# A change to a kernel

A Trainium2 kernel in raw Bass. Each change is traced through the code before it is run; then its result is given, and at the end why.

## The inputs

From the reference program:

~~~python
D_MODEL = 1024
BATCH = 1
SEQ = 256
DEPTH = 1
HEAD_DIM = 128
DSA_HEADS = 4
MOBA_HEADS = 4
IDX_HEADS = 8
IDX_DIM = 64
DSA_TOPK_MAX = 256
MOBA_BLOCK = 256
MOBA_TOPK = 3
D_FF = -(-8 * D_MODEL // 768) * 256
ROPE_THETA = 10000.0
EPS = 1e-6
NEG = -1e30
DSA_Q_BLOCK = 128
MOBA_Q_BLOCK = 32
DSA_W = DSA_HEADS * HEAD_DIM
MOBA_W = MOBA_HEADS * HEAD_DIM
IN_SIZES = (DSA_W, DSA_W, DSA_W, IDX_HEADS * IDX_DIM, IDX_DIM, IDX_HEADS,
            MOBA_W, MOBA_W, MOBA_W, D_MODEL, D_MODEL)
IN_W = sum(IN_SIZES)
N_MOD = 6
DEPTH_2 = 2
N_A_LAYERS = DEPTH_2 // 2
N_B_LAYERS = DEPTH_2 - N_A_LAYERS
D_FF_2 = 2816
CONV_WIDTH = 3
N_HEADS = 16
HEAD_DIM_2 = D_MODEL // N_HEADS
N_KV_GROUPS = 4
HEADS_PER_GROUP = N_HEADS // N_KV_GROUPS
CMP_BLOCK = 32
CMP_STRIDE = 16
CMP_HIDDEN = 4 * HEAD_DIM_2
SEL_BLOCK = 64
N_SELECT = 16
WINDOW = 512
N_BRANCH = 3
N_KV_SLOTS = 6
QUERY_CHUNK = 32
FORCE_SCORE = 1e9
MASK_SCORE = -1e30
_drawn_inputs = setup_inputs
def setup_inputs(seed=0):
    out = dict(first_inputs(seed))
    for name, value in second_inputs(seed + 1).items():
        if name != "x":
            out[name + "_2"] = value
    return out
def setup_inputs(seed=0):
    import zlib
    import numpy as np
    out = dict(_drawn_inputs(seed))
    spreads = {}
    factors = {'g_mix_norm': 3.996,
     'g_ffn_norm': 2.802,
     'g_q_dsa': 8.0,
     'g_k_dsa': 8.0,
     'g_q_moba': 8.0,
     'g_k_moba': 8.0,
     'ffn_norm_2': 4.331,
     'kv_norm_2': 8.0,
     'cmp_pos_2': 3.219,
     'cmp_b1_2': 61.434,
     'k_norm_2': 8.0,
     'q_norm_2': 8.0}
    for name, (base, spread) in spreads.items():
        noise = np.random.default_rng([zlib.crc32(name.encode()), seed]).standard_normal(out[name].shape)
        drawn = base * np.exp(spread * noise) if base else spread * noise
        out[name] = __import__('jax').numpy.asarray(drawn.astype(out[name].dtype))
    for name, factor in factors.items():
        out[name] = (out[name] * factor).astype(out[name].dtype)
    return out
~~~

## The kernel

This version passes the check below. Parts that the changes do not touch are left out, as marked.

~~~python
from contextlib import ExitStack
import numpy as np
import concourse.bass as bass
from concourse import mybir
ALU = mybir.AluOpType
ACT = mybir.ActivationFunctionType
F32 = mybir.dt.float32
F32R = mybir.dt.float32r
AX = mybir.AxisListType
P = 128
T = 256
TT = T // P
D = 1024
KT = D // P
FF = 2816
GC = 256
NJ = FF // GC
UNIT = 2048
RING = 3
EARLY = 5
HD = 128
NH = 4
IH, ID = 8, 64
TOPK = 64
NQ, DH, NG = 16, 64, 4
CB, CS = 32, 16
NC = (T - CB) // CS + 1
EPS = 1e-6
NEG = -1e30
TAKEN = -3e38
HI_SCALE = (IH ** -0.5) * (ID ** -0.5)
C_ID, C_ONE, C_COSH, C_SINH = 0, 128, 256, 512
C_COSI, C_SINI, C_MASK, C_CM, C_CV, C_END = 768, 896, 1024, 1280, 1312, 1344
def constant_table():
    t = np.zeros((P, C_END), np.float32)
    t[:, C_ID:C_ID + P] = np.eye(P, dtype=np.float32)
    t[:, C_ONE:C_ONE + P] = 1.0
    for dim, at_cos, at_sin in ((HD, C_COSH, C_SINH), (ID, C_COSI, C_SINI)):
# ... lines 39 to 53 left out
def make_plan():
    plan, units = [], []
    def add(kind, **a):
        item = dict(a, kind=kind)
        plan.append(item)
        return item
    def lin(stage, chunk, parts, extra=(), before_evac=()):
        for part in range(parts):
            add("lin", stage=stage, chunk=chunk, part=part, parts=parts, unit=len(units))
            units.append((stage, chunk, part))
            for e in extra[part:part + 1]:
                for a in e:
                    plan.extend(a)
        plan.extend(before_evac)
        add("evac", stage=stage, chunk=chunk)
    def tgroup(stage, n, **a):
        return [dict(a, kind="tp", stage=stage, g=g) for g in range(n)]
    def mods(m):
        add("mod", m=m, half=0)
        add("mod", m=m, half=1)
        add("tp", stage="mod", g=m)
    def ffn(f, stage, norm, last=False):
        add("ffn", f=f, stage=stage, norm=norm, last=last, unit=len(units))
        for j in range(NJ + 1):
            if j < NJ:
                units.extend([(stage, j, 0), (stage, j, 1)])
            if j > 0:
                units.append((stage + "_d", j - 1, 0))
    def norm(n, plain):
        if plain:
            plan.extend(tgroup("norm", 4, norm=n))
            add("square")
        else:
            add("square")
            add("scale_x", norm=n)
            plan.extend(tgroup("normf", 4, norm=n))
    def attention(items, slots):
        steps = []
        for i in range(len(items) + 2):
            s = []
            if i < len(items):
                s += [dict(items[i], kind="qk"), dict(items[i], kind="sm")]
            if 1 <= i <= len(items):
                s.append(dict(items[i - 1], kind="tp", stage="p", g=0))
            if i >= 2:
                s.append(dict(items[i - 2], kind="pv"))
            steps.append(s)
        return [steps[k * len(steps) // slots:(k + 1) * len(steps) // slots] for k in range(slots)]
    def part(stage, chunk, number, parts, after=(), inside=()):
        subs = len(inside) if inside else 1
        for q in range(subs):
            add("lin", stage=stage, chunk=chunk, part=number, parts=parts, unit=len(units), sub=q, subs=subs)
            if inside:
                plan.extend(inside[q])
        units.append((stage, chunk, number))
        for a in after:
            plan.extend(a)
        add("then split", unit=len(units) - 1)
    def evac(stage, chunk=0):
        return [dict(kind="evac", stage=stage, chunk=chunk)]
    def mod(m, half):
        return [dict(kind="mod", m=m, half=half)]
    def mod_sum(m):
        return [dict(kind="tp", stage="mod", g=m)]
    def topk(tt, piece):
        return [dict(kind="topk", tt=tt, piece=piece)]
    def spread(steps, parts):
        n = 4 * parts
        quarters = [sum(steps[k * len(steps) // n:(k + 1) * len(steps) // n], []) for k in range(n)]
        return [quarters[4 * p_:4 * p_ + 4] for p_ in range(parts)]
    index = [[[dict(kind="ix", tt=tt, pair=pr)] for pr in range(4)] for tt in range(TT)]
    add("init")
    for m in range(2):
        mods(m)
    add("square")
    mods(2)
    add("scale_x", norm=0)
    mods(3)
    add("mod_a", norm=0)
    add("then split", unit=-RING)
    plan.extend(tgroup("normf", 2, norm=0))
    add("then split", unit=1 - RING)
    plan.extend(tgroup("normf", 4, norm=0)[2:])
    part("ki", 0, 0, 1)
    part("qi", 0, 0, 2, [evac("ki"), mod(4, 0)])
    part("qi", 0, 1, 2, [tgroup("ki", 1), mod(4, 1)])
    part("qb", 0, 0, 2, [evac("qi"), mod_sum(4), mod(5, 0)])
    part("qb", 0, 1, 2, [tgroup("qi", 2), mod(5, 1)])
    part("kb", 0, 0, 2, [evac("qb"), mod_sum(5)])
    part("kb", 0, 1, 2, [tgroup("qb", 2), mod(6, 0)], index[0])
    part("vb", 0, 0, 2, [evac("kb"), mod(6, 1)])
# ... lines 145 to 195 left out
    plan.extend([dict(kind="tp", stage="kvt", g=g, c=2) for g in range(2)])
# ... lines 197 to 200 left out
        plan.append(dict(kind="tp", stage="hc", g=0, c=s))
        add("cmp", s=s)
    plan.append(dict(kind="tp", stage="kc", g=0))
# ... lines 204 to 210 left out
        plan.append(dict(kind="tp", stage="pc", g=0, c=tt, tt=tt))
# ... lines 212 to 221 left out
    def split(upto):
        nonlocal s
        while s <= upto and s < len(units):
            full.append(dict(kind="split", unit=s))
            s += 1
    for item in plan:
# ... lines 228 to 237 left out
        if item["kind"] == "ffn":
            n = 3 * NJ
            item["have"] = s
            s = min(item["unit"] + n + RING, len(units))
    count = {}
    def number(key, n=1):
        count[key] = count.get(key, 0) + n
        return count[key] - n
    raw = []
    unit_raw, pair_after, pi_of = {}, {}, {}
    last_p = None
    for item in full:
        k = item["kind"]
        item["n"] = number("kind " + k)
        if k == "split":
            unit_raw[item["unit"]] = len(raw)
            raw.append(("unit", item["unit"]))
        if k == "mod":
            item["raw"] = len(raw)
            item["by"] = "pool" if item["m"] >= 4 else "dve"
            item["of"] = number("mod by " + item["by"])
            raw.append(("mod", item["m"], item["half"], item["by"], item["of"]))
        if k == "lin" and item["part"] == 0 and item.get("sub", 0) == 0:
            pi_of[item["stage"], item["chunk"]] = item["pi"] = number("pi")
            item["pair_before"] = count.get(f"pair{item['pi'] % 2}", 0)
        elif k in ("lin", "evac"):
            item["pi"] = pi_of[item["stage"], item["chunk"]]
        if k == "evac":
            st = item["stage"]
            if st not in ("out1", "co", "wo"):
                pair_after[item["pi"]] = number(f"pair{item['pi'] % 2}") + 1
            if st in ("qi", "qb", "kb", "qa", "ka"):
# ... lines 270 to 293 left out
    find, made = {}, {}
    for item in full:
        k, st = item["kind"], item.get("stage")
        if k == "tp":
            key = item["it"] if st == "p" else (item["c"], item["g"]) if "c" in item else item["g"]
            find["tg", st, key] = item["tg"]
            if st in ("norm", "normf", "o", "merged", "on", "cb"):
                made = dict(made, **{str(2 * item["g"] + q): item["tg"] for q in range(2)})
        if k == "lin":
            find["pi", st, item["chunk"]] = item["pi"]
            find["unit", st, item["chunk"]] = item["unit"]
        if k == "glu":
            find["glu tg"] = item["tg"]
        if k == "mod":
            find["mod", item["m"]] = item["by"], item["of"]
        if k in ("lin", "ffn", "glu"):
            item["need"] = made
    freed = [("raw_done", r[1] + 1) if r[0] == "unit" else ("mod_used_" + r[3], r[4] + 1) for r in raw]
    return full, units, raw, unit_raw, find, pair_after, freed
def turn(r):
    return (r - EARLY) // RING + 1
PAIRED = ("norm", "normf", "o", "merged", "on")
def two_block_program(nc, A, out):
    plan, units, raws, unit_raw, find, pair_after, freed = make_plan()
    def rows(w):
        return w.rearrange("(k p) n -> p k n", p=P)
    w_mod, w_in = rows(A["w_mod"][0]), rows(A["w_in"][0])
    gate_up = [rows(A["w_gate_up"][0])] + [rows(A["ffn_w_gate_up_2"][l, i]) for l in range(2) for i in range(2)]
# ... lines 322 to 326 left out
        stage, c, part = units[u]
        ks = slice(4 * part, 4 * part + 4)
        if stage in in_at:
# ... lines 330 to 333 left out
        if stage in plain:
# ... lines 335 to 350 left out
    with ExitStack() as ctx:
        def sb(name, shape, dt=F32):
            return ctx.enter_context(nc.sbuf_tensor(name, [P, *shape], dt))
        sems = {}
        def sem(name):
            if name not in sems:
                sems[name] = ctx.enter_context(nc.semaphore(name))
            return sems[name]
        raw = sb("raw_ring", [RING, UNIT])
# ... lines 360 to 368 left out
        const = sb("const", [C_END])
# ... lines 370 to 372 left out
        rows1 = sb("rows1", [P])
        rows2 = sb("rows2", [P])
        cols1 = sb("cols1", [P])
        cols2 = sb("cols2", [56])
        c_act = sb("c_act", [KT])
# ... lines 378 to 383 left out
        half = sb("half", [16])
# ... lines 385 to 392 left out
        used = [0]
        def carve(*shape):
            n = int(np.prod(shape))
            v = arena[:, used[0]:used[0] + n]
            used[0] += n
            assert used[0] <= arena_size, (used[0], arena_size)
            if len(shape) == 1:
                return v
            names = "abcd"[:len(shape)]
            return v.rearrange(f"p ({' '.join(names)}) -> p {' '.join(names)}",
                               **{k: s for k, s in zip(names[1:], shape[1:])})
        s_s = carve(2, T)
        p_s = carve(2, T)
        pt_s = carve(2, T)
        base = used[0]
        gains = carve(4, HD)
        tab_c, tab_s = carve(TT, HD), carve(TT, HD)
        early_at = [used[0]]
        q_t, k_t = carve(NH, T), carve(NH, T)
        early_at.append(used[0])
        v_s = carve(TT, 512)
        qi_t = carve(4, T)
        ki_t = carve(T)
        o1 = carve(TT, D)
        early_at += [used[0], used[0] + UNIT]
        sig = carve(TT, 2, D)
        gt = carve(2, D)
        b_row = arena[:, 0:D]
        acc = carve(2, 512)
        pq = carve(TT, 512)
        early_at.append(used[0])
        ro = carve(TT, 512)
        score = carve(TT, T)
        mask_d = carve(TT, T)
        kiw = carve(TT, 72)
        kid = carve(TT, P)
        wi = carve(TT, IH)
        rl = carve(2, T)
        early = [v.rearrange("p (k n) -> p k n", k=4) for v in
                 (arena[:, at:at + UNIT] for at in early_at)]
        hf = pq
        rope_a, rope_b = glu_s[:, :, :].rearrange("p a b -> p (a b)"), glu_a[:, :, :].rearrange("p a b -> p (a b)")
        print("block 1 arena", used[0], arena_size)
        used[0] = base
# ... lines 437 to 440 left out
        used[0] = base
# ... lines 442 to 468 left out
        ident = const[:, C_ID:C_ID + P]
        ones = const[:, C_ONE:C_ONE + P]
        bank = [ctx.enter_context(nc.psum_tensor(f"bank{b}", [P, 512], F32)) for b in range(8)]
        def mask_of(item):
            if item["b"] == "dsa":
                return mask_d[:, item["tt"], 0:P * (item["tt"] + 1)]
            return const[:, C_MASK + P * (1 - item["tt"]):C_MASK + 2 * P]
        def wait_group(eng, tg):
            eng.wait_ge(sem(f"t_free{tg % 2}"), tg // 2 + 1)
        def wait_bank(eng, tg):
            if tg >= 2:
                eng.wait_ge(sem(f"t_free{tg % 2}"), tg // 2)
        def wait_pair(eng, pi):
            eng.wait_ge(sem(f"pair_free{pi % 2}"), pair_after[pi])
        def wait_product(eng, stage, chunk):
            eng.wait_ge(sem("unit_used"), find["unit", stage, chunk] + 1)
        xu = {}
        for n, u in enumerate((0, 1, 2, 3, 4, 5, 5, 6, 7)):
            xu[n] = u
        def unit_view(ring, u, shape):
            v = ring[:, u % RING, 0:int(np.prod(shape))]
            names = "abc"[:len(shape)]
            return v.rearrange(f"p ({' '.join(names)}) -> p {' '.join(names)}",
                               **{k: s for k, s in zip(names[1:], shape[1:])})
        def unit_size(u):
            return unit_source(u)[1]
        class Tick:
            def __init__(self, eng, name):
                self.eng, self.sem, self.count = eng, sem(name), 0
            def __call__(self, ins):
                ins.then_inc(self.sem, 1)
                self.count += 1
                return self.count
            def wait(self, n=None):
                self.eng.wait_ge(self.sem, self.count if n is None else n)
            def step(self, ins):
                self(ins)
                self.wait()
        def ffn_loop(item):
            return (3, 3 if item["last"] else 4)
        def mod_half(eng, tick, item):
            m, hh, r = item["m"], item["half"], item["raw"]
            if r < EARLY:
                eng.wait_ge(sem(f"early_full{r}"), 16)
            else:
                eng.wait_ge(sem(f"raw_full{r % RING}"), 32 * turn(r))
            if item["of"] == 0:
                eng.wait_ge(sem("c_ready"), 1)
            if hh == 0 and m >= 2:
                eng.wait_ge(sem("t_done"), find["tg", "mod", m - 2] + 1)
            wv = early[r] if r < EARLY else raw[:, r % RING, :].rearrange("p (k n) -> p k n", k=4)
            a = acc[:, m % 2, :]
            used = sem("mod_used_" + item["by"])
            if item["by"] == "pool":
                tick.step(eng.tensor_tensor(wv, wv, c_act[:, 4 * hh:4 * hh + 4].unsqueeze(2).to_broadcast([P, 4, 512]), ALU.mult))
                tick.step(eng.tensor_tensor(wv[:, 0:2, :], wv[:, 0:2, :], wv[:, 2:4, :], ALU.add))
                if hh == 0:
                    eng.tensor_tensor(a, wv[:, 0, :], wv[:, 1, :], ALU.add).then_inc(used, 1)
                else:
                    tick.step(eng.tensor_tensor(wv[:, 0, :], wv[:, 0, :], wv[:, 1, :], ALU.add))
                    eng.tensor_tensor(a, a, wv[:, 0, :], ALU.add).then_inc(used, 1)
                eng.wait_ge(used, item["of"] + 1)
                return
            for kk in range(4):
                kt = 4 * hh + kk
                if kt == 0:
                    ins = eng.tensor_scalar(a, wv[:, kk, :], c_act[:, 0:1], None, ALU.mult)
                else:
                    ins = eng.scalar_tensor_tensor(a, wv[:, kk, :], c_act[:, kt:kt + 1], a, ALU.mult, ALU.add)
                if kk < 3:
                    tick.step(ins)
                else:
                    ins.then_inc(used, 1)
                    eng.wait_ge(used, item["of"] + 1)
        block = ctx.enter_context(nc.Block())
        @block.sync
        def _(sp):
            def fill(slot, words, src):
                v, full = raw[:, slot, 0:words], sem(f"raw_full{slot}")
                if len(src.shape) == 3:
                    sp.dma_start(v.rearrange("p (k n) -> p k n", k=src.shape[1]), src).then_inc(full, 32)
                    return
                v = v.rearrange("p (k s n) -> p k s n", k=src.shape[1], s=2)
                for half_ in range(2):
                    sp.dma_start(v[:, :, half_, :], src[:, :, half_, :]).then_inc(full, 16)
            sp.dma_start(const[:, 0:C_COSH], A["const"][:, 0:C_COSH]).then_inc(sem("const_full"), 16)
            sp.dma_start(rows2[0:8, :], A["c"].rearrange("a (r q) -> (a r) q", q=P)).then_inc(sem("c_full"), 16)
            sp.dma_start(rows2[8:56, :], A["b_mod"].rearrange("a (r q) -> (a r) q", q=P)).then_inc(sem("c_full"), 16)
            loops = {}
            for item in plan:
                if item["kind"] == "ffn":
                    first, turns = 3, 3
                    u0 = item["unit"] + 2 + 3 * (first - 1) + RING
                    loops[unit_raw[u0]] = (item, first, turns)
            r = 0
            while r < len(raws):
                if r in loops:
                    item, first, turns = loops[r]
                    f = item["f"]
                    gu = gate_up[f].rearrange("p k (s n) -> p k s n", s=2)
                    with sp.Fori(0, turns) as i:
                        for h in range(2):
                            for q in range(3):
                                rr = r + 3 * h + q
                                sp.wait_ge(sem("raw_done"), raws[rr - RING][1] + 1 + i * 6)
                                slot = rr % RING
                                if q < 2:
                                    at = (i * 2 + (first + 1 + h)) * GC
                                    src = gu[:, 4 * q:4 * q + 4, :, bass.ds(at, GC)]
                                else:
                                    src = down[f][:, bass.ds((i * 2 + (first + h)) * 2, 2), :]
                                fill(slot, UNIT, src)
                    r += 6 * turns
                    continue
                if r < EARLY:
                    _, m, hf_, _, _ = raws[r]
                    sp.dma_start(early[r], w_mod[:, 4 * hf_:4 * hf_ + 4, 512 * m:512 * m + 512]).then_inc(sem(f"early_full{r}"), 16)
                    r += 1
                    continue
                if r >= RING + EARLY:
                    name, value = freed[r - RING]
                    sp.wait_ge(sem(name), value)
                if raws[r][0] == "mod":
                    _, m, hf_, _, _ = raws[r]
                    src, words = w_mod[:, 4 * hf_:4 * hf_ + 4, 512 * m:512 * m + 512], UNIT
                else:
                    src, words = unit_source(raws[r][1])
                fill(r % RING, words, src)
                r += 1
            for tt in range(TT):
                sp.wait_ge(sem("x_ready"), 4 * 8)
                sp.dma_start(out.rearrange("(t p) d -> p t d", p=P)[:, tt, :], x[:, tt, :]).then_inc(sem("stored"), 16)
            sp.wait_ge(sem("stored"), 16 * TT)
        @block.gpsimd
        def _(pool):
            tick = Tick(pool, "pool_tick")
            def inverse_root(dst, src, width, scale, done):
                tick.step(pool.tensor_scalar(src, src, 1.0 / width, EPS, ALU.mult, ALU.add))
                n = dst.free_size() if callable(dst.free_size) else dst.free_size
                hv = half[0:dst.shape[0], 0:n]
                if len(dst.shape) == 3:
                    hv = hv.rearrange("p (a b) -> p a b", a=dst.shape[1])
                ins = pool.tensor_tensor(dst, src, hv, ALU.pow)
                if scale != 1.0:
                    tick.step(ins)
                    ins = pool.tensor_scalar(dst, dst, scale, None, ALU.mult)
                ins.then_inc(sem(done), 1)
            tick.step(pool.memset(half[:, :], -0.5))
            for item in plan:
                k = item["kind"]
                if k == "mod" and item["by"] == "pool":
                    mod_half(pool, tick, item)
                if k == "square":
                    pool.wait_ge(sem("ss_ready"), item["n"] + 1)
                    inverse_root(rstd[:, :], ss[:, :], D, 1.0, "rstd_ready")
                if k == "evac" and item["stage"] in ("qb", "kb", "qa", "ka"):
                    pool.wait_ge(sem("qss_ready"), item["nq"] + 1)
                    if item["stage"][0] == "q":
                        dst = rq[:, 0 if item["stage"] == "qa" else 1, :, :]
                        inverse_root(dst, qss[:, :, 0:NH], HD, -HD ** -0.5, "qr_ready")
                    else:
                        inverse_root(qr[:, :, 0:NH], qss[:, :, 0:NH], HD, 1.0, "qr_ready")
                if k == "evac" and item["stage"] == "kv" and item["chunk"]:
                    pool.wait_ge(sem("qss_ready"), item["nq"] + 1)
                    inverse_root(qr[:, :, 0:NG], qss[:, :, 0:NG], DH, 1.0, "qr_ready")
                if k == "evac" and item["stage"] == "qg":
                    pool.wait_ge(sem("qss_ready"), item["nq"] + 1)
                    c = item["chunk"]
                    inverse_root(rqn[:, :, 8 * c:8 * c + 8], qss[:, :, :], DH, -DH ** -0.5, "qr_ready")
                if k == "cmp" and item["s"] == 0:
                    pool.wait_ge(sem("qss_ready"), item["nq"] + 1)
                    inverse_root(qr[0:60, 0, 0:1], qss[0:60, 0, 0:1], DH, 1.0, "qr_ready")
                if k == "lin" and item["stage"] == "kv" and item["chunk"] == 0 and item["part"] == 0:
                    pool.wait_ge(sem("x_ready"), 4 * xu[5])
                    pool.dma_start(kgb[:, 0:3, :], A["k_norm_2"].rearrange("(o a) b -> o a b", o=1).to_broadcast([P, 3, DH])).then_inc(sem("small_full"), 16)
                    pool.dma_start(kgb[:, 3, :], A["q_norm_2"].to_broadcast([P, DH])).then_inc(sem("small_full"), 16)
                    pool.dma_start(w2, A["cmp_w2_2"].rearrange("s (k p) d -> p s k d", p=P)).then_inc(sem("small_full"), 16)
                    pool.dma_start(b1r[0:1], A["cmp_b1_2"].rearrange("(o s) n -> o s n", o=1)).then_inc(sem("small_full"), 16)
                    pool.memset(v_bd, 0.0)
                    pool.memset(pc, 0.0)
                    pool.memset(hc_p, 0.0).then_inc(sem("zeros_ready"), 1)
        @block.scalar
        def _(act):
            tick = Tick(act, "act_tick")
            r1 = [A["g_mix_norm"], A["g_ffn_norm"], A["ffn_norm_2"], A["mix_norm_2"], A["kv_norm_2"], A["conv_w_2"], A["cmp_pos_2"]]
            act.dma_start(x[:, :, :], A["x"][0].rearrange("(t p) d -> p t d", p=P)).then_inc(sem("x_full"), 16)
            at = 0
            for a in r1:
                n = int(np.prod(a.shape)) // P
                flat = a if len(a.shape) == 1 else (a.rearrange("a b -> (a b)") if len(a.shape) == 2 else a.rearrange("a b c -> (a b c)"))
                act.dma_start(rows1[at:at + n, :], flat.rearrange("(r q) -> r q", q=P)).then_inc(sem("rows_full"), 16)
                at += n
            assert at == P
            for i, g in enumerate(("g_q_dsa", "g_k_dsa", "g_q_moba", "g_k_moba")):
                act.dma_start(gains[:, i, :], A[g].to_broadcast([P, HD])).then_inc(sem("gains_full"), 16)
            act.dma_start(b_row[0:1, :], A["b_mod"][0:1, 2 * D:3 * D]).then_inc(sem("b_row_full"), 16)
            act.dma_start(const[:, C_COSH:], A["const"][:, C_COSH:]).then_inc(sem("tables_full"), 16)
            def split(u, r, gate):
                act.wait_ge(sem(f"raw_full{r % RING}"), 32 * turn(r))
                if gate is not None:
                    act.wait_ge(sem("unit_used"), gate)
                words = unit_size(u)
                act.activation(w_hi[:, u % RING, 0:words], raw[:, r % RING, 0:words], ACT.Copy)\
                   .then_inc(sem("hi_ready"), 1)
            for item in plan:
                k = item["kind"]
                if k == "init":
                    act.wait_ge(sem("c_t_done"), 1)
                    act.activation(c_act[:, :], bank[5][:, 0:KT], ACT.Silu).then_inc(sem("c_ready"), 1)
                if k == "split":
                    u = item["unit"]
                    split(u, unit_raw[u], u - RING + 1 if u >= RING else None)
                if k == "square":
                    n = item["n"]
                    if n == 0:
                        act.wait_ge(sem("x_full"), 16)
                    else:
                        act.wait_ge(sem("x_ready"), 4 * xu[n])
                        act.wait_ge(sem("rstd_ready"), n)
                    for tt in range(TT):
                        ins = act.activation(junk[:, :], x[:, tt, :], ACT.Square, accum_out=ss[:, tt:tt + 1])
                        tick.step(ins) if tt < TT - 1 else ins.then_inc(sem("ss_ready"), 1)
                if k == "tp":
                    st, tg, g = item["stage"], item["tg"], item["g"]
                    b = bank[6 + tg % 2]
                    if st in PAIRED or st in ("qi", "qb", "kb", "qa", "ka", "ki", "kvt", "qn", "hc", "kc", "pc") or \
                            (st == "p" and item["it"] % 2 == 0):
                        act.wait_ge(sem("t_done"), tg + 1)
# ... lines 697 to 816 left out
                            act.wait_ge(sem("t_done"), find["tg", "qn", (0, 1)] + 1)
# ... lines 818 to 833 left out
                        act.wait_ge(sem("t_done"), find["tg", "p", it - 2] + 1)
                    act.activation(p_s[:, it % 2, 0:n], s_s[:, it % 2, 0:n], ACT.Exp, scale=-1.0,
                                   bias=mn[:, it:it + 1], accum_out=sm[:, it:it + 1]).then_inc(sem("exp_done"), 1)
                if k == "sigmoid":
                    act.wait_ge(sem("o_ready"), 2 * NH * TT)
                    act.dma_start(b_row[0:1, :], A["b_mod"][0:1, 5 * D:6 * D]).then_inc(sem("b_row_full"), 16)
                    for c_ in range(2):
                        wait_pair(act, find["pi", "gb", c_])
# ... lines 842 to 864 left out
                    act.wait_ge(sem("t_done"), item["tg"] + 1)
# ... lines 866 to 874 left out
                        def next_split(q):
                            u = item["unit"] + (2 + 3 * (jb - 1) if jb else 0) + q + RING
                            if u >= len(units) or u < item["have"]:
                                return
                            split_at(u)
                        def split_at(u):
                            act.wait_ge(sem(f"raw_full{unit_raw[u] % RING}"), 32 * turn(unit_raw[u]) + two(32))
                            act.wait_ge(sem("unit_used"), u - RING + 1 + two(3))
                            act.activation(w_hi[:, u % RING, :], raw[:, unit_raw[u] % RING, :], ACT.Copy)\
                               .then_inc(sem("hi_ready"), 1)
# ... lines 885 to 894 left out
                            act.wait_ge(sem("t_done"), tg + 1 + two(1))
# ... lines 896 to 910 left out
        def _(dve):
            tick = Tick(dve, "dve_tick")
            updates = [0]
            def lo_split(u, r, two=lambda a: 0):
                dve.wait_ge(sem("hi_ready"), u + 1 + two(3))
                words = unit_size(u)
                dve.tensor_tensor(w_lo[:, u % RING, 0:words], raw[:, r % RING, 0:words],
                                  w_hi[:, u % RING, 0:words].bitcast(F32), ALU.subtract).then_inc(sem("raw_done"), 1)
            def rope(dst, src, cos, sin, heads, w, done=None):
                n = heads * w
                s3 = src.rearrange("p (h w) -> p h w", h=heads)
                a3 = rope_a[:, 0:n].rearrange("p (h w) -> p h w", h=heads)
                b3 = rope_b[:, 0:n].rearrange("p (h w) -> p h w", h=heads)
                def over(t):
                    return t.unsqueeze(1).to_broadcast([P, heads, t.shape[-1]])
                tick(dve.tensor_tensor(a3, s3, over(cos), ALU.mult))
                tick(dve.tensor_tensor(b3[:, :, 0:w // 2], s3[:, :, w // 2:w], over(sin[:, 0:w // 2]), ALU.mult))
                tick.step(dve.tensor_tensor(b3[:, :, w // 2:w], s3[:, :, 0:w // 2], over(sin[:, w // 2:w]), ALU.mult))
                ins = dve.tensor_tensor(dst, rope_a[:, 0:n], rope_b[:, 0:n], ALU.add)
                tick.step(ins) if done is None else ins.then_inc(sem(done), 1)
# ... lines 931 to 939 left out
                    if updates[0] >= 2:
                        dve.wait_ge(sem("x_ready"), updates[0] - 1)
                    tick.step(dve.tensor_tensor(tmp, src, g, ALU.mult))
                    ins = dve.tensor_tensor(xv, tmp, xv, ALU.add)
                ins.then_inc(sem("x_ready"), 1)
                updates[0] += 1
            for item in plan:
                k = item["kind"]
                if k == "split":
                    lo_split(item["unit"], unit_raw[item["unit"]])
                if k == "mod" and item["by"] == "dve":
                    mod_half(dve, tick, item)
                    if item["m"] == 0 and item["half"] == 1:
                        dve.wait_ge(sem("init_done"), 1)
                        tick(dve.tensor_copy(cols1[:, :], bank[6][:, 0:P]))
                        dve.tensor_copy(cols2[:, :], bank[7][:, 0:56]).then_inc(sem("cols_ready"), 1)
                if k == "mod_a":
                    n = item["norm"]
                    for g in range(6 * n, 6 * n + 4):
                        wait_group(dve, find["tg", "mod", g])
                    dve.scalar_tensor_tensor(mod_s[:, n, :], modc[:, n, 8:16], 1.0, cols1[:, 8 * n:8 * n + 8],
                                             ALU.add, ALU.mult).then_inc(sem("mod_ready"), 1)
                if k == "scale_x":
                    dve.wait_ge(sem("rstd_ready"), item["norm"] + 1)
                    for tt in range(TT):
                        ins = dve.tensor_scalar(o1[:, tt, :], x[:, tt, :], rstd[:, tt:tt + 1], None, ALU.mult)
                        ins.then_inc(sem("xn_ready"), 1)
                if k == "tp":
                    st, tg, g = item["stage"], item["tg"], item["g"]
                    b = bank[6 + tg % 2]
                    free = sem(f"t_free{tg % 2}")
                    if st == "mod":
                        dve.wait_ge(sem("t_done"), tg + 1)
# ... lines 973 to 975 left out
                        else:
                            n, at = (0, which) if which < 2 else (1, which - 3)
                            at = 8 * at + 4 * (g % 2)
                            bc = 8 + 4 * g
                            dve.tensor_tensor(modc[:, n, at:at + 4], b[:, 0:4], cols2[:, bc:bc + 4], ALU.add).then_inc(free, 1)
                    if st in PAIRED:
                        dve.wait_ge(sem("hi_t"), item["hl"] + 1)
# ... lines 983 to 1000 left out
                        dve.wait_ge(sem("t_done"), tg + 1)
# ... lines 1002 to 1009 left out
                        dve.wait_ge(sem("t_done"), tg + 1)
# ... lines 1011 to 1021 left out
                if k == "evac":
# ... lines 1023 to 1045 left out
                    elif st in ("qb", "kb", "qa", "ka"):
                        gi = ("qa", "ka", "qb", "kb").index(st)
                        if item["nq"] == 0:
                            dve.wait_ge(sem("gains_full"), 16 * 4)
                            dve.wait_ge(sem("tables_full"), 16)
                        gv = gains[:, gi, :]
                        for tt in range(TT):
# ... lines 1053 to 1064 left out
                        dve.wait_ge(sem("t_done"), find["tg", before, 1] + 1)
# ... lines 1066 to 1079 left out
                    elif st == "ki":
                        wait_pair(dve, pi)
                        dve.wait_ge(sem("tables_full"), 16)
                        for tt in range(TT):
                            tick.step(dve.tensor_scalar(wi[:, tt, :], kiw[:, tt, ID:ID + IH], HI_SCALE, None, ALU.mult))
# ... lines 1085 to 1099 left out
                            dve.wait_ge(sem("t_done"), find["tg", "kvt", (1, 1)] + 1)
# ... lines 1101 to 1170 left out
                        dve.wait_ge(sem("t_done"), find["tg", "pc", (0, 0)] + 1)
# ... lines 1172 to 1244 left out
                        def next_lo(q):
                            u = item["unit"] + (2 + 3 * (jb - 1) if jb else 0) + q + RING
                            if u >= len(units) or u < item["have"]:
                                return
                            lo_split(u, unit_raw[u], two)
# ... lines 1250 to 1282 left out
        def _(pe):
            def free_pairs(item):
                for q, n in enumerate(item["pairs_before"]):
                    if n:
                        pe.wait_ge(sem(f"pair_free{q}"), n)
            def three(dst, hi, lo, whi, wlo, start, stop):
                pe.matmul(dst, hi, whi, start=start, stop=False)
                pe.matmul(dst, hi, wlo, start=False, stop=False)
                return pe.matmul(dst, lo, whi, start=False, stop=stop)
            def glu_unit(u, half_, need=None, two=lambda a: 0):
                pe.wait_ge(sem("raw_done"), u + 1 + two(3))
                for kk in range(4):
                    kt = 4 * half_ + kk
                    if need is not None and kt % 2 == 0:
                        wait_group(pe, need[str(kt)])
                    wv = [r_[:, u % RING, 512 * kk:512 * kk + 512] for r_ in (w_hi, w_lo)]
                    for tt in range(TT):
                        ins = three(bank[tt][:, :], h_hi[:, kt, tt * P:(tt + 1) * P], h_lo[:, kt, tt * P:(tt + 1) * P],
                                    wv[0], wv[1], kt == 0, kt == KT - 1)
                return ins
            def glu_transposes(tg, gi, two=lambda a: 0, one=0):
                if tg >= 2:
                    pe.wait_ge(sem(f"t_free{tg % 2}"), tg // 2 + one)
                for tt in range(TT):
                    pe.wait_ge(sem("act_ready"), 2 * gi + tt + 1 + two(2))
                    for kk in range(2):
                        ins = pe.transpose(bank[6 + tg % 2][:, kk * T + tt * P:kk * T + (tt + 1) * P],
                                           glu_a[:, tt, kk * P:(kk + 1) * P], ident)
                ins.then_inc(sem("t_done"), 1)
            for item in plan:
                k = item["kind"]
                if k == "init":
                    pe.wait_ge(sem("const_full"), 16)
                    pe.wait_ge(sem("c_full"), 16 * 2)
                    pe.transpose(bank[5][:, 0:KT], rows2[0:KT, :], ident[0:KT, 0:KT]).then_inc(sem("c_t_done"), 1)
                    pe.transpose(bank[7][:, 0:56], rows2[0:56, :], ident[0:56, 0:56])
                    pe.wait_ge(sem("rows_full"), 16 * 7)
                    pe.transpose(bank[6][:, 0:P], rows1[:, :], ident).then_inc(sem("init_done"), 1)
                    pe.wait_ge(sem("c_ready"), 1)
                    pe.wait_ge(sem("cols_ready"), 1)
                if k == "lin":
                    st, c, part, u, pi = item["stage"], item["chunk"], item["part"], item["unit"], item["pi"]
                    sub, subs = item.get("sub", 0), item.get("subs", 1)
                    pe.wait_ge(sem("raw_done"), u + 1)
                    b = [bank[2 * (pi % 2) + tt] for tt in range(TT)]
                    if part == 0 and sub == 0:
                        if item["pair_before"]:
                            pe.wait_ge(sem(f"pair_free{pi % 2}"), item["pair_before"])
                    if st == "cm":
                        pe.wait_ge(sem("xp_ready"), c + 1)
                        if part == 0:
                            pe.wait_ge(sem("small_full"), 16 * 4)
                            pe.matmul(b[0][0:60, 0:256], ones[0:1, 0:60], b1r[0:1, c, :], start=True, stop=False)
                        for kk in range(8):
                            kt = 8 * part + kk
                            wv = [r_[:, u % RING, 256 * kk:256 * kk + 256] for r_ in (w_hi, w_lo)]
                            ins = three(b[0][0:60, 0:256], xp_hi[:, kt, :], xp_lo[:, kt, :], wv[0], wv[1], False, kt == 15)
# ... lines 1340 to 1345 left out
                    for q, kt in enumerate(kts):
                        if q * subs // len(kts) != sub:
                            continue
                        if kt % 2 == 0:
                            wait_group(pe, item["need"][str(kt)])
                        wv = [r_[:, u % RING, n * q:n * q + n] for r_ in (w_hi, w_lo)]
                        for tt in range(TT):
                            first_ = q == 0 and (single or part == 0)
                            last_ = q == len(kts) - 1 and (single or part == 1)
                            ins = three(b[tt][:, 0:n], h_hi[:, kt, tt * P:(tt + 1) * P], h_lo[:, kt, tt * P:(tt + 1) * P],
                                        wv[0], wv[1], first_, last_)
                    if sub == subs - 1:
                        ins.then_inc(sem("unit_used"), 1)
                if k == "tp":
                    st, tg, g = item["stage"], item["tg"], item["g"]
                    b = bank[6 + tg % 2]
                    wait_bank(pe, tg)
                    if "outputs" in item:
                        pe.wait_ge(sem("o_ready"), item["outputs"])
                    if st == "mod":
                        by, of = find["mod", g]
                        pe.wait_ge(sem("mod_used_" + by), of + 1)
                        a = acc[:, g % 2, :]
                        if g // 2 in (2, 5):
                            i5 = g // 2 // 3
                            pe.wait_ge(sem("b_row_full"), 16 * (i5 + 1))
                            pe.matmul(b[:, :], ones, a, start=True, stop=False)
                            ins = pe.matmul(b[:, :], ones[0:1, :], b_row[0:1, 512 * (g % 2):512 * (g % 2) + 512],
                                            start=False, stop=True)
                        else:
                            for q in range(4):
                                ins = pe.matmul(b[:, q:q + 1], a[:, q * P:(q + 1) * P], ones[:, 0:1], start=True, stop=True)
# ... lines 1378 to 1447 left out
                    ins.then_inc(sem("t_done"), 1)
# ... lines 1449 to 1575 left out
_INS = ["x", "c", "w_mod", "b_mod", "g_mix_norm", "g_ffn_norm", "w_in", "g_q_dsa", "g_k_dsa", "g_q_moba", "g_k_moba",
# ... lines 1577 to 1579 left out
def kernel(**inputs):
# ... lines 1581 to 1586 left out
    for name in _INS:
        a = _np.ascontiguousarray(inputs[name])
        arrays[f"in_{name}_dram"] = a
        args[name] = nc.dram_tensor(f"in_{name}_dram", a.shape, _mybir.dt.from_np(a.dtype), kind="ExternalInput").ap()
    arrays["const_dram"] = constant_table()
    args["const"] = nc.dram_tensor("const_dram", (P, C_END), F32, kind="ExternalInput").ap()
    out = nc.dram_tensor("out_0_dram", (T, D), F32, kind="ExternalOutput").ap()
# ... lines 1594 to 1597 left out
~~~

## The check

Each version is built for the chip and then run in the instruction-level simulator with its race detector on. The run must end, and the outputs must be finite and agree with the reference within bounds. A version can fail by a data race, a semaphore race, a deadlock, NaN or inf, wrong values, a read of memory that it has not written, or a refusal by the build. The simulator fills memory that was never written with NaN and refuses most reads of bytes that still belong to an earlier tile.

## Change 1, to the kernel above

~~~diff
--- before.py
+++ after.py
@@ -17,7 +17,7 @@
 NJ = FF // GC
 UNIT = 2048
 RING = 3
-EARLY = 5
+EARLY = 6
 HD = 128
 NH = 4
 IH, ID = 8, 64
@@ -68,10 +68,6 @@
         add("evac", stage=stage, chunk=chunk)
     def tgroup(stage, n, **a):
         return [dict(a, kind="tp", stage=stage, g=g) for g in range(n)]
-    def mods(m):
-        add("mod", m=m, half=0)
-        add("mod", m=m, half=1)
-        add("tp", stage="mod", g=m)
     def ffn(f, stage, norm, last=False):
         add("ffn", f=f, stage=stage, norm=norm, last=last, unit=len(units))
         for j in range(NJ + 1):
@@ -123,12 +119,11 @@
         return [quarters[4 * p_:4 * p_ + 4] for p_ in range(parts)]
     index = [[[dict(kind="ix", tt=tt, pair=pr)] for pr in range(4)] for tt in range(TT)]
     add("init")
-    for m in range(2):
-        mods(m)
+    plan.extend(mod(0, 0) + mod(0, 1) + mod(1, 0) + mod(1, 1) + mod_sum(0))
     add("square")
-    mods(2)
+    plan.extend(mod_sum(1) + mod(2, 0) + mod(2, 1))
     add("scale_x", norm=0)
-    mods(3)
+    plan.extend(mod(3, 0) + mod(3, 1) + mod_sum(2) + mod_sum(3))
     add("mod_a", norm=0)
     add("then split", unit=-RING)
     plan.extend(tgroup("normf", 2, norm=0))
@@ -254,7 +249,7 @@
             raw.append(("unit", item["unit"]))
         if k == "mod":
             item["raw"] = len(raw)
-            item["by"] = "pool" if item["m"] >= 4 else "dve"
+            item["by"] = "pool" if item["m"] >= 4 else ("pe", "dve")[item["m"] % 2]
             item["of"] = number("mod by " + item["by"])
             raw.append(("mod", item["m"], item["half"], item["by"], item["of"]))
         if k == "lin" and item["part"] == 0 and item.get("sub", 0) == 0:
@@ -306,6 +301,7 @@
             find["glu tg"] = item["tg"]
         if k == "mod":
             find["mod", item["m"]] = item["by"], item["of"]
+            find["raw", item["m"]] = item["raw"]
         if k in ("lin", "ffn", "glu"):
             item["need"] = made
     freed = [("raw_done", r[1] + 1) if r[0] == "unit" else ("mod_used_" + r[3], r[4] + 1) for r in raw]
@@ -416,6 +412,7 @@
         o1 = carve(TT, D)
         early_at += [used[0], used[0] + UNIT]
         sig = carve(TT, 2, D)
+        early_at.append(used[0])
         gt = carve(2, D)
         b_row = arena[:, 0:D]
         acc = carve(2, 512)
@@ -650,19 +647,7 @@
         @block.scalar
         def _(act):
             tick = Tick(act, "act_tick")
-            r1 = [A["g_mix_norm"], A["g_ffn_norm"], A["ffn_norm_2"], A["mix_norm_2"], A["kv_norm_2"], A["conv_w_2"], A["cmp_pos_2"]]
             act.dma_start(x[:, :, :], A["x"][0].rearrange("(t p) d -> p t d", p=P)).then_inc(sem("x_full"), 16)
-            at = 0
-            for a in r1:
-                n = int(np.prod(a.shape)) // P
-                flat = a if len(a.shape) == 1 else (a.rearrange("a b -> (a b)") if len(a.shape) == 2 else a.rearrange("a b c -> (a b c)"))
-                act.dma_start(rows1[at:at + n, :], flat.rearrange("(r q) -> r q", q=P)).then_inc(sem("rows_full"), 16)
-                at += n
-            assert at == P
-            for i, g in enumerate(("g_q_dsa", "g_k_dsa", "g_q_moba", "g_k_moba")):
-                act.dma_start(gains[:, i, :], A[g].to_broadcast([P, HD])).then_inc(sem("gains_full"), 16)
-            act.dma_start(b_row[0:1, :], A["b_mod"][0:1, 2 * D:3 * D]).then_inc(sem("b_row_full"), 16)
-            act.dma_start(const[:, C_COSH:], A["const"][:, C_COSH:]).then_inc(sem("tables_full"), 16)
             def split(u, r, gate):
                 act.wait_ge(sem(f"raw_full{r % RING}"), 32 * turn(r))
                 if gate is not None:
@@ -675,6 +660,18 @@
                 if k == "init":
                     act.wait_ge(sem("c_t_done"), 1)
                     act.activation(c_act[:, :], bank[5][:, 0:KT], ACT.Silu).then_inc(sem("c_ready"), 1)
+                    r1 = [A["g_mix_norm"], A["g_ffn_norm"], A["ffn_norm_2"], A["mix_norm_2"], A["kv_norm_2"], A["conv_w_2"], A["cmp_pos_2"]]
+                    at = 0
+                    for a in r1:
+                        n = int(np.prod(a.shape)) // P
+                        flat = a if len(a.shape) == 1 else (a.rearrange("a b -> (a b)") if len(a.shape) == 2 else a.rearrange("a b c -> (a b c)"))
+                        act.dma_start(rows1[at:at + n, :], flat.rearrange("(r q) -> r q", q=P)).then_inc(sem("rows_full"), 16)
+                        at += n
+                    assert at == P
+                    for i, g in enumerate(("g_q_dsa", "g_k_dsa", "g_q_moba", "g_k_moba")):
+                        act.dma_start(gains[:, i, :], A[g].to_broadcast([P, HD])).then_inc(sem("gains_full"), 16)
+                    act.dma_start(b_row[0:1, :], A["b_mod"][0:1, 2 * D:3 * D]).then_inc(sem("b_row_full"), 16)
+                    act.dma_start(const[:, C_COSH:], A["const"][:, C_COSH:]).then_inc(sem("tables_full"), 16)
                 if k == "split":
                     u = item["unit"]
                     split(u, unit_raw[u], u - RING + 1 if u >= RING else None)
@@ -949,10 +946,11 @@
                     lo_split(item["unit"], unit_raw[item["unit"]])
                 if k == "mod" and item["by"] == "dve":
                     mod_half(dve, tick, item)
-                    if item["m"] == 0 and item["half"] == 1:
+                    if item["m"] == 1 and item["half"] == 1:
                         dve.wait_ge(sem("init_done"), 1)
-                        tick(dve.tensor_copy(cols1[:, :], bank[6][:, 0:P]))
-                        dve.tensor_copy(cols2[:, :], bank[7][:, 0:56]).then_inc(sem("cols_ready"), 1)
+                        tick(dve.tensor_copy(cols1[:, :], bank[4][:, 0:P]))
+                        dve.tensor_copy(cols2[:, :], bank[4][:, P:P + 56]).then_inc(sem("cols_ready"), 1)
+                        dve.wait_ge(sem("cols_ready"), 1)
                 if k == "mod_a":
                     n = item["norm"]
                     for g in range(6 * n, 6 * n + 4):
@@ -1315,11 +1313,9 @@
                     pe.wait_ge(sem("const_full"), 16)
                     pe.wait_ge(sem("c_full"), 16 * 2)
                     pe.transpose(bank[5][:, 0:KT], rows2[0:KT, :], ident[0:KT, 0:KT]).then_inc(sem("c_t_done"), 1)
-                    pe.transpose(bank[7][:, 0:56], rows2[0:56, :], ident[0:56, 0:56])
+                    pe.transpose(bank[4][:, P:P + 56], rows2[0:56, :], ident[0:56, 0:56])
                     pe.wait_ge(sem("rows_full"), 16 * 7)
-                    pe.transpose(bank[6][:, 0:P], rows1[:, :], ident).then_inc(sem("init_done"), 1)
-                    pe.wait_ge(sem("c_ready"), 1)
-                    pe.wait_ge(sem("cols_ready"), 1)
+                    pe.transpose(bank[4][:, 0:P], rows1[:, :], ident).then_inc(sem("init_done"), 1)
                 if k == "lin":
                     st, c, part, u, pi = item["stage"], item["chunk"], item["part"], item["unit"], item["pi"]
                     sub, subs = item.get("sub", 0), item.get("subs", 1)
@@ -1362,7 +1358,17 @@
                     wait_bank(pe, tg)
                     if "outputs" in item:
                         pe.wait_ge(sem("o_ready"), item["outputs"])
-                    if st == "mod":
+                    if st == "mod" and find["mod", g][0] == "pe":
+                        if g == 0:
+                            pe.wait_ge(sem("c_ready"), 1)
+                        halves = [find["raw", g] - 1, find["raw", g]]
+                        for r in halves:
+                            pe.wait_ge(sem(f"early_full{r}"), 16)
+                        for q in range(4):
+                            for kt in range(KT):
+                                ins = pe.matmul(b[:, q:q + 1], early[halves[kt // 4]][:, kt % 4, q * P:(q + 1) * P],
+                                                c_act[:, kt:kt + 1], start=kt == 0, stop=kt == KT - 1)
+                    elif st == "mod":
                         by, of = find["mod", g]
                         pe.wait_ge(sem("mod_used_" + by), of + 1)
                         a = acc[:, g % 2, :]
~~~

### Trace

1. Inventory, in diff order.
- `EARLY` 5 to 6: early buffers, `turn(r)`, and the sp bound `RING + EARLY`.
- `mods` removed. The plan becomes mod 0, mod 1, sum 0, square, sum 1, mod 2, scale_x, mod 3, sum 2, sum 3.
- `item["by"]` becomes `("pe", "dve")[m % 2]` for m < 4, which renumbers `of`.
- `find["raw", m]` is new.
- `early_at` gains an entry at the start of `gt`.
- act: the loads of rows1, gains, b_row and tables move behind the Silu.
- dve: the cols copies move to m == 1 and read bank 4, with a new wait on `cols_ready`.
- pe init: both row transposes go to bank 4, and its waits on `c_ready` and `cols_ready` disappear.
- pe tp: sums 0 and 2 read the early buffers directly against `c_act`.

2. Raw numbering. Raws 0..7 are (0,0), (0,1), (1,0), (1,1), (2,0), (2,1), (3,0), (3,1). `find["raw", m]` is overwritten by the second half, so g=0 gives halves [0, 1] and g=2 gives [4, 5]. Both indices lie below EARLY=6. Mods 1 and 3 are dve, with `of` 0, 1, 2, 3. From m=4 on the work is pool as before.

3. Do six disjoint 2048-word areas exist? Index 0 covers `q_t, k_t` (1024 + 1024). Index 1 covers `v_s` and `qi_t` (1024 + 1024). Indices 2 and 3 fill `sig` (4096). Index 4 is `gt` (2048) exactly and ends where `acc` begins. Index 5 is `ro, score, mask_d` (1024 + 512 + 512) and ends before `kiw`. `o1`, written early by scale_x, lies between index 1 and index 2. `gains` and the tables lie below index 0, and `b_row` is words 0..1023. No carve was added, so the total is unchanged.

4. Ring turns. Raw 6 goes to slot 0, raw 7 to slot 1, raw 8 to slot 2, each with turn 1. Raw 9 is slot 0, turn 2. Mod 3 waits for `raw_full0` and `raw_full1` at 32, which a three-dimensional fill supplies in one increment of 32. Sp waits from r=9 on: `freed[6]` is `("mod_used_dve", 3)`, and mod (3,0) has `of` 2, so its completion makes 3. Raw 10 waits for 4, and raw 11 for the release of raw 8. Could sp wait for `mod_used_pe`, which nobody increments? Only raws 0, 1, 4 and 5 carry that name and the smallest index consulted is 6. No such wait is issued. In the FFN loops producer and consumer stay matched, since both use r, and the consumer's `turn` counts the fills of the slot.

5. PE sum 0. It waits `c_ready` >= 1, `early_full0` and `early_full1` >= 16. Then q=0, kt=0 reads `early[0][:, 0, 0:128]` with `c_act[:, 0:1]`; kt=4 moves to `early[1][:, 0, ...]`; q=3, kt=7 reads `early[1][:, 3, 384:512]`. The result is [128, 1], summed over all 1024 rows, the same quantity as the old acc followed by ones. Operands are SBUF F32 and the output is PSUM. Does `start` for column q+1 spoil column q? Per the Trainium skill's PSUM page, `first_mm` clears bits and not data, and column q's group has already ended. The values stand.

6. Sum 2 is tg 2 on bank 6. `wait_bank` asks `t_free0` >= 1, the evacuation of sum 0. `early_full4` and `early_full5` are awaited, and `c_act` was covered by the g=0 wait earlier on PE.

7. Can later writers hit the early buffers while PE reads them? `gt` is shared with index 4; the gate groups use g=4, 5, 10 and 11, later in PE's order, and their evacuation stands behind `t_done`. The exact gt write is left out. `ro`, `score` and `mask_d` serve evacuations and index work after PE products that follow sum 2 in program order; some of those writes are left out too. The Trainium skill's TensorE page says matmuls start and complete in program order, so waiting on a later product covers sum 2's reads. `q_t`, `v_s` and `qi_t` follow likewise.

8. `acc` reuse. Mod 1 writes acc[1]; PE sum 1 waits `mod_used_dve` >= 2. Mod 3 half 0 waits `t_done` >= 2 before rewriting acc[1]. Sum 3 waits `mod_used_dve` >= 4. Pool's mod 4 uses acc[0] behind sum 2's `t_done`, and no earlier instruction wrote acc[0].

9. Bank 4. PE writes columns 128..183, then 0..127, and the second transpose raises `init_done`. Ordered completion covers the first. DVE waits `init_done` before both copies, and no later PE instruction up to sum 1 writes bank 4. ACT's Silu reads bank 5, so there is no shared bank. With PE's `cols_ready` wait gone, what keeps a later write to bank 4 behind the copies? DVE waits `cols_ready` before evacuating sum 0, and that evacuation raises `t_free0`. PE needs it for sum 2, before any product or score. Bank 5 is closed by `c_ready` at g=0. Banks 6 and 7 no longer hold the rows, so sums 0 and 1 may overwrite them freely.

10. Are `cols2` and `cols1` visible to DVE? The evacuation of sum 0 reads `cols2`; the new wait on `cols_ready` stands in front of it. The VectorE page warns that a same-engine read after write needs a semaphore, and this supplies one. `cols1` is copied before `cols2` on the strict FIFO and counted in `dve_tick`; mod 3's later `tick.step` waits include that count before mod_a reads it. Modc reads in mod_a are covered by `wait_group` for all four sums.

11. Deadlock. Sp loads const and c; PE transposes c; ACT waits `c_t_done`, runs Silu, then issues the row loads; PE waits `rows_full` 112 and raises `init_done`. ACT depends on none of the later steps. DVE does mod 1, waits `init_done`, evacuates sum 0 and then sum 1. Sum 1 needs only `mod_used_dve` 2. Scale_x needs `rstd_ready`, from ACT's square and pool. Mod 3 needs `t_done` 2, already reachable. Sum 2 needs `t_free0` 1, sum 3 needs `t_free1` 1. The chain has no cycle.

12. The moved ACT loads. `rows1` is guarded by `rows_full`, gains by `gains_full` 64, b_row by `b_row_full`, and the tables by `tables_full` in the printed readers. PE's ident and ones lie in the first const DMA, guarded by `const_full`. The locals `a, n, at, i, g` do not overwrite `k`, which the following tests use. Some readers of gains and tables are left out; the first evacuations that need them show their waits.

13. Weighing. No fault was found. The riskiest new access is PE's direct read of early buffers 4 and 5, closed by `pe.wait_ge(sem(f"early_full{r}"), 16)` and by in-order PE completion. Next is the reuse of bank 4, closed by DVE's `cols_ready` wait followed by `t_free0`. The remaining risk is in omitted lines that touch `gt` or bank 4. The forecast is a pass.

Verdict before the run: it passes the check (chance of passing: 88 in 100).

### Result

The version passed the check.

## Why change 1 passed

A near version failed with a data race:

~~~text
RaceCondition: Single-core race (core 0)
READ(cols2) without proper synchronization with prior op WRITE(cols2) which is DVE instruction #10, but this READ is only synchronized with DVE instructions through #8.
Prior Instruction I-2674 : DVE TensorCopy out=[dt.float32@cols2_set:[[56, 128], [1, 56]]] in=[dt.float32@bank4_set+128:[[512, 128], [1, 56]]]  update:S[cols_ready]++1
Current Instruction I-2676 : DVE TensorTensor wait:S[t_done]>=1 out=[dt.float32@modc_set:[[32, 128], [1, 4]]] in=[dt.float32@bank6_set:[[512, 128], [1, 4]], dt.float32@cols2_set+8:[[56, 128], [1, 4]]] op=AluOpType.add  update:S[t_free0]++1
~~~

From that version to this one:

~~~diff
--- before.py
+++ after.py
@@ -951,4 +951,5 @@
                         tick(dve.tensor_copy(cols1[:, :], bank[4][:, 0:P]))
                         dve.tensor_copy(cols2[:, :], bank[4][:, P:P + 56]).then_inc(sem("cols_ready"), 1)
+                        dve.wait_ge(sem("cols_ready"), 1)
                 if k == "mod_a":
                     n = item["norm"]
~~~

The easiest place to break is the evacuation of modulation sum 0, which reads `cols2`. In the earlier kernel PE executed `pe.wait_ge(sem("cols_ready"), 1)` at init, before any sum. DVE's later wait on `t_done` therefore also implied that the `cols2` copy had completed.

The change removes that PE wait and makes sum 0 depend on `c_ready` and two `early_full` semaphores, so `t_done` >= 1 says nothing about DVE's copy. The added `dve.wait_ge(sem("cols_ready"), 1)` restores the order on DVE itself.

The near version lacks only that line. Mod 1 issues eight DVE operations, the `cols1` copy is #9 and the `cols2` copy is #10. The last wait that covers DVE's own work is the one on `mod_used_dve`, which reaches #8. I-2676 reads `cols2` after waiting only for `t_done`, and the message names I-2674 as the unsynchronized write.

The deciding rule is in the Trainium skill's VectorE page: DRAIN does not make a same-engine read-after-write safe; a semaphore does. The message applies the same rule. The wait also precedes the evacuation that raises `t_free0`, which PE needs before sum 2, so the bank 4 reads finish before PE goes on to any product. How the near version behaves on a chip is not run.

The trace in hindsight. The forecast was right. Step 10 decided it: it named the `cols2` read, the new wait and the VectorE page's warning. Step 13 ranked the direct reads of the early buffers first and listed the DVE wait only for bank 4, although the near run shows that the same line also guards `cols2`. Step 7 rests on left-out writers of `gt` and of the index buffers, and step 12 on left-out readers of the gains and tables. The pass settles both doubts for the simulator, along with the omitted uses of bank 4; it settles none of them for a chip.

To carry over. When a change removes another engine's wait on a producer, check whether that wait was also ordering the producer engine's own later read; on VectorE, program order alone does not cover a read after write.
